# A change to a kernel

A Trainium2 kernel in Tile for eight cores. Each change is traced through the code before it is run; then its result is given, and at the end why.

## The inputs

From the reference program:

~~~python
D_MODEL = 1024
BATCH = 1
SEQ = 256
DEPTH = 2
MIX_WIDTH = D_MODEL
A_HEADS = 8
A_HEAD_DIM = 64
IDX_HEADS = 8
IDX_DIM = 64
TOPK_MAX = 256
Q_BLOCK = 128
B_HEADS = 4
B_KEY_DIM = 64
B_VAL_DIM = 128
GATE_RANK = 16
GATE_TAU = 16.0
CHUNK = 64
D_FF = 2816
N_EXPERTS = 8
TOP_K_EXPERTS = 2
MOE_BLOCK = 256
N_DENSE = (DEPTH + 1) // 2
N_MOE = DEPTH // 2
DN_ALPHA = (2 * DEPTH) ** 0.25
DN_BETA = (8 * DEPTH) ** -0.25
NORM_EPS = 1e-5
A_Q_W = A_HEADS * A_HEAD_DIM
A_K_W = A_HEAD_DIM
A_V_W = A_HEAD_DIM
I_Q_W = IDX_HEADS * IDX_DIM
I_K_W = IDX_DIM
I_W_W = IDX_HEADS
B_Q_W = B_HEADS * B_KEY_DIM
B_K_W = B_HEADS * B_KEY_DIM
B_V_W = B_HEADS * B_VAL_DIM
B_G_W = B_HEADS * B_VAL_DIM
B_A_W = GATE_RANK
SEG_WIDTHS = (A_Q_W, A_K_W, A_V_W, I_Q_W, I_K_W, I_W_W, B_Q_W, B_K_W, B_V_W, B_G_W, B_A_W)
VALUE_SEGS = (2, 8)
PROJ_WIDTH = A_Q_W + A_K_W + A_V_W + I_Q_W + I_K_W + I_W_W + B_Q_W + B_K_W + B_V_W + B_G_W + B_A_W
kernel_name = 'hybrid_dsa_gla_deepnorm_moe'
def setup_float32(seed: int = 0) -> dict:
    key = jax.random.key(0)
    ks = jax.random.split(key, 20)
    f32 = jnp.float32
    nrm = lambda k, shape: jax.random.normal(k, shape, f32)
    col_scale = jnp.concatenate([
        jnp.full((w,), DN_BETA if i in VALUE_SEGS else 1.0, f32) for i, w in enumerate(SEG_WIDTHS)])
    return {
        'x': nrm(ks[0], (BATCH, SEQ, D_MODEL)),
        'c': nrm(ks[1], (BATCH, D_MODEL)),
        'w_in': nrm(ks[2], (DEPTH, D_MODEL, PROJ_WIDTH)) * (D_MODEL ** -0.5) * col_scale,
        'w_a2': nrm(ks[3], (DEPTH, GATE_RANK, B_HEADS * B_KEY_DIM)) * (GATE_RANK ** -0.5),
        'b_a': 0.1 * nrm(ks[4], (DEPTH, B_HEADS * B_KEY_DIM)),
        'gla_norm_g': 1.0 + 0.1 * nrm(ks[5], (DEPTH, B_VAL_DIM)),
        'w_out': nrm(ks[6], (DEPTH, MIX_WIDTH, D_MODEL)) * (MIX_WIDTH ** -0.5) * DN_BETA,
        'w_mod': nrm(ks[7], (DEPTH, D_MODEL, 6 * D_MODEL)) * (D_MODEL ** -0.5) * 0.1,
        'b_mod': 0.01 * nrm(ks[8], (DEPTH, 6 * D_MODEL)),
        'ln_g': 1.0 + 0.1 * nrm(ks[9], (DEPTH, 2, D_MODEL)),
        'ln_b': 0.02 * nrm(ks[10], (DEPTH, 2, D_MODEL)),
        'ffn_w_gate': nrm(ks[11], (N_DENSE, D_MODEL, D_FF)) * (D_MODEL ** -0.5),
        'ffn_w_up': nrm(ks[12], (N_DENSE, D_MODEL, D_FF)) * (D_MODEL ** -0.5),
        'ffn_w_down': nrm(ks[13], (N_DENSE, D_FF, D_MODEL)) * (D_FF ** -0.5) * DN_BETA,
        'w_router': nrm(ks[14], (N_MOE, D_MODEL, N_EXPERTS)) * (D_MODEL ** -0.5),
        'b_router': 0.01 * nrm(ks[15], (N_MOE, N_EXPERTS)),
        'moe_w_gate': nrm(ks[16], (N_MOE, N_EXPERTS, D_MODEL, D_FF)) * (D_MODEL ** -0.5),
        'moe_w_up': nrm(ks[17], (N_MOE, N_EXPERTS, D_MODEL, D_FF)) * (D_MODEL ** -0.5),
        'moe_w_down': nrm(ks[18], (N_MOE, N_EXPERTS, D_FF, D_MODEL)) * (D_FF ** -0.5) * DN_BETA,
    }
def setup_float32(seed=0):
    import zlib
    import numpy as np
    out = dict(_drawn_inputs(seed))
    spreads = {}
    factors = {'b_a': 4.067, 'b_mod': 2.701, 'b_router': 21.744}
    for name, (base, spread) in spreads.items():
        noise = np.random.default_rng([zlib.crc32(name.encode()), seed]).standard_normal(out[name].shape)
        drawn = base * np.exp(spread * noise) if base else spread * noise
        out[name] = __import__('jax').numpy.asarray(drawn.astype(out[name].dtype))
    for name, factor in factors.items():
        out[name] = (out[name] * factor).astype(out[name].dtype)
    return out
def setup_inputs():
    return {k: jnp.asarray(v).astype(jnp.bfloat16) for k, v in setup_float32(0).items()}
~~~

## The kernel

This version passes the check below. Parts that the changes do not touch are left out, as marked.

~~~python
import concourse.bass as bass
from concourse import mybir
F32, BF = mybir.dt.float32, mybir.dt.bfloat16
AF, OP, AX = mybir.ActivationFunctionType, mybir.AluOpType, mybir.AxisListType
R8 = [list(range(8))]
ALPHA = 4.0 ** 0.25
EPS = 1e-5
BIG = 1.0e9
ALLC = ("core_a", "core_b", "hbm")
def input_shard_spec():
    return {
        "ffn_w_gate": (None, None, ALLC),
# ... lines 13 to 18 left out
def kernel(tc, ins, outs):
    nc = tc.nc
    out = outs[0]
    pid = nc.partition_id()
    hd = pid // 2
    V, S, G, T = nc.vector, nc.scalar, nc.gpsimd, nc.tensor
    with (
        tc.sbuf_pool(name="cst", bufs=1) as cst,
        tc.sbuf_pool(name="wts", bufs=1) as wts,
        tc.sbuf_pool(name="act", bufs=1) as ab,
        tc.psum_pool(name="ps", bufs=8) as psp,
    ):
        cnt = [0]
        def ps(shape, dt=F32):
            cnt[0] += 1
            return psp.tile(shape, dt, tag="ps", name=f"ps{cnt[0]}")
# ... lines 35 to 41 stand in the diff
            elif tag in ("xt", "xT", "hkt", "ys", "yr", "hrow", "htok", "outT"):
                tag, bufs = "t4k", 2
            elif tag == "hT":
                bufs = 1
            return ab.tile(shape, dt, tag=tag, name=nm, bufs=bufs)
        def bk(ap, n):
            return ap.unsqueeze(2).to_broadcast([128, 8, n])
        def bt(ap):
            return ap.unsqueeze(1).to_broadcast([128, 8, 32])
        def table(name):
            tc.keep_in_program_order(S.preload_act_table_set(name))
        table("natural_log_exp_and_others")
        vecs = cst.tile([128, 128], BF, name="vecs")
        vecc = cst.tile([8, 128], BF, name="vecc")
        xt = sb([128, 2, 1024], BF, "xt")
        wmod = [wts.tile([128, 8, 768], BF, tag="wmod", name="wmod0")]
        wmain, wgla, wout = [], [], []
        win = [ins["w_in"][l, :, :].rearrange("(k p) c -> p k c", p=128) for l in range(2)]
        wmd = [ins["w_mod"][l, :, :].rearrange("(k p) c -> p k c", p=128) for l in range(2)]
# ... lines 61 to 66 stand in the diff
        def load_rows(dst, src, splits):
            for k0, k1, c0, c1 in splits:
                sp(out=dst[:, k0:k1, c0:c1], in_=src[:, k0:k1, c0:c1])
# ... lines 70 to 77 stand in the diff
                gate(g[0:1, 0, 384:385], src)
            sp(out=g[:, :, 384:400], in_=win[l][:, :, 2760:2776])
            for dst, src, n, st in ((128, 1736, 128, 2), (0, 1224, 64, 4), (64, 1480, 64, 4), (256, 2248, 128, 2)):
                for q in range(0, 8, st):
                    sp(out=g[:, q:q + st, dst:dst + n], in_=win[l][:, q:q + st, bass.ds(hd * n + src, n)])
            wgla.append(g)
        R3 = [p for q in range(8) for p in ((q, q + 1, 0, 512), (q, q + 1, 512, 1024))]
        def load_wout(l, src=None):
            w = wts.tile([128, 8, 1024], BF, tag="wout", name=f"wout{l}")
            if src is not None:
                gate(w[0:1, 0, 0:1], src)
            load_rows(w, ins["w_out"][l, :, :].rearrange("(k p) c -> p k c", p=128), R3)
            wout.append(w)
        load_mod(wmod[0][:, :, 0:256], 0, 0, 256, 256, 4)
        for b in range(2):
            sp(out=xt[:, b, :], in_=ins["x"][0, b * 128:(b + 1) * 128, :])
        wa2 = cst.tile([16, 2, 64], BF, name="wa2")
        ba2h = cst.tile([128, 2], BF, name="ba2h")
        ba2 = cst.tile([128, 2], F32, name="ba2")
        wr = cst.tile([128, 8, 8], BF, name="wr")
        brt = cst.tile([1, 8], BF, name="brt")
        load_win(0)
        sp(out=wa2[:], in_=ins["w_a2"][:, :, bass.ds(hd * 64, 64)].rearrange("l r d -> r l d"))
# ... lines 101 to 112 stand in the diff
        fu = fw_[:, 2816:5632].rearrange("p (k c) -> p k c", k=8)
        fd = fw_[:, 5632:8704].rearrange("p (k c) -> p k c", k=3)
        for t, n in ((fg, "ffn_w_gate"), (fu, "ffn_w_up")):
            load_rows(t, ins[n][0, :, :].rearrange("(k p) c -> p k c", p=128), [(q, q + 2, 0, 352) for q in range(0, 8, 2)])
        load_rows(fd[:, 0:2, :], ins["ffn_w_down"][0, 0:256, :].rearrange("(k p) c -> p k c", p=128), R3[0:4])
        sp(out=fd[0:96, 2, :], in_=ins["ffn_w_down"][0, 256:352, :])
        sp(out=wr[:], in_=ins["w_router"][0, :, :].rearrange("(k p) c -> p k c", p=128))
        sp(out=brt[:], in_=ins["b_router"][:, :])
# ... lines 121 to 123 left out
        def load_late():
            wmod.append(wts.tile([128, 8, 768], BF, tag="wmod", name="wmod1"))
            load_mod(wmod[1][:, :, 0:512], 1, 0, 512, 768, 1)
            load_mod(wmod[1][:, :, 512:768], 1, 512, 256, 768, 2)
            load_win(1)
        def gate(dst, src):
            G.tensor_copy(dst, src)
        experts = [(t, n, q, c) for c in range(0, 2816, 470) for q in range(8) for t, n in ((mg, "moe_w_gate"), (mu, "moe_w_up"))]
        def load_experts(a, b, src):
            for i_, (t, n, q, c) in enumerate(experts[a:b]):
                e = min(c + 470, 2816)
                sp(out=mu7[0][:, c:e] if t is mu and q == 7 else t[:, q, c:e], in_=ins[n][0, 0, q * 128:(q + 1) * 128, c:e])
        ident = cst.tile([128, 128], BF, name="ident")
        G.memset(ident[:], 1.0)
        G.affine_select(out=ident[:], in_=ident[:], pattern=[[1, 128]], compare_op=OP.is_equal, fill=0.0, base=0, channel_multiplier=-1)
        ones_m = cst.tile([128, 128], BF, name="ones_m")
        V.memset(ones_m[:], 1.0 / 1024)
        ones_v = cst.tile([128, 128], BF, name="ones_v")
        V.memset(ones_v[:], 1.0 / 128)
        epst = cst.tile([128, 1], F32, name="epst")
        V.memset(epst[:], EPS)
# ... lines 145 to 160 stand in the diff
        nc01 = cst.tile([32, 256], F32, name="nc01")
        G.tensor_copy(nc01[:], strip[:, bass.ds((7 - pid) * 32, 256)])
        tri = cst.tile([128, 64], F32, name="tri")
        V.memset(tri[:], 1.0)
        for b in range(2):
            G.affine_select(out=tri[b * 64:(b + 1) * 64, :], in_=tri[b * 64:(b + 1) * 64, :], pattern=[[1, 64]],
                            compare_op=OP.is_ge, fill=0.0, base=0, channel_multiplier=-1)
        rst = cst.tile([128, 128], F32, name="rst")
        V.memset(rst[:], 1.0)
        V.memset(rst[:].rearrange("p (c t) -> p c t", c=2)[:, :, 0:1], 0.0)
        hsel = cst.tile([128, 2, 8], F32, name="hsel")
        G.memset(hsel[:], 1.0)
        for b in range(2):
            sub = hsel[:, b, :].rearrange("p (j c) -> p j c", c=2)
            G.memset(hsel[:, b, :], 0.0)
            G.memset(sub[:, :, b:b + 1], 1.0)
            G.affine_select(out=hsel[:, b, :], in_=hsel[:, b, :], pattern=[[-32, 4], [0, 2]], compare_op=OP.is_ge, fill=0.0, base=0, channel_multiplier=1)
            G.affine_select(out=hsel[:, b, :], in_=hsel[:, b, :], pattern=[[32, 4], [0, 2]], compare_op=OP.is_ge, fill=0.0, base=31, channel_multiplier=-1)
        vpc = ps([128, 8], BF)
        T.transpose(vpc[:], vecc[:], ident[0:8, 0:8])
        cf = cst.tile([128, 8], F32, name="cf")
        V.tensor_copy(cf[:], vpc[:])
        cact = cst.tile([128, 8], BF, name="cact")
        ce = cst.tile([128, 8], F32, name="ce")
        S.activation(ce[:], vpc[:], AF.Exp, scale=-1.0)
        V.tensor_scalar(out=ce[:], in0=ce[:], scalar1=1.0, scalar2=None, op0=OP.add)
        V.reciprocal(ce[:], ce[:])
        V.tensor_tensor(out=cact[:], in0=ce[:], in1=cf[:], op=OP.mult)
        vT = cst.tile([128, 78], F32, name="vT")
        def vec_rows(a, b):
            vps = ps([128, b - a], BF)
            T.transpose(vps[:], vecs[a:b, :], ident[a:b, a:b])
            V.tensor_copy(vT[:, a:b], vps[:])
        onesr = cst.tile([1, 128], BF, name="onesr")
        V.memset(onesr[:], 1.0)
        one1 = cst.tile([128, 128], BF, name="one1")
        V.memset(one1[:], 1.0)
        ups = cst.tile([128, 128], BF, name="ups")
        G.memset(ups[:], 1.0)
        G.affine_select(out=ups[:], in_=ups[:], pattern=[[1, 128]], compare_op=OP.is_gt, fill=0.0, base=0, channel_multiplier=-1)
        iota = cst.tile([128, 256], BF, name="iota")
        G.iota(iota[:], pattern=[[1, 256]], base=0, channel_multiplier=0, allow_small_or_imprecise_dtypes=True)
# ... lines 203 to 213 left out
        mall = cst.tile([128, 12, 8], F32, name="mall")
        msc = cst.tile([128, 12, 8], F32, name="msc")
        arrived = []
        mods = [(mall[:, 0:6, :], msc[:, 0:6, :]), (mall[:, 6:12, :], msc[:, 6:12, :])]
        def mod_phase(w, v0, j0, nj):
            mp = ps([128, 8])
            for i in range(nj):
                for k in range(8):
                    T.matmul(mp[:, i:i + 1], lhsT=w[:, k, i * 128:(i + 1) * 128], rhs=cact[:, k:k + 1], start=(k == 0), stop=(k == 7))
            mloc = cst.tile([128, nj], F32, name=f"mloc{j0}")
# ... lines 224 to 236 stand in the diff
            for kk in range(4):
                for b in range(2):
                    T.transpose(xp[:, kk, b * 128:(b + 1) * 128], xt[:, b, (half * 4 + kk) * 128:(half * 4 + kk + 1) * 128], ident[:])
            (S.copy if half else V.tensor_copy)(
                xT[:, :, half * 4:(half + 1) * 4, :].rearrange("p r k t -> p k r t"),
                xp[:].rearrange("p k (r t) -> p k r t", r=8))
        xo = sb([128, 8, 32], F32, "xo", 2)
        V.tensor_copy(xo[:].unsqueeze(1), xT[:, bass.ds(pid, 1), :, :])
        def affine(dst, src, g, b, eng):
            tmp = sb([128, 8, 32], F32, "aff", 2)
            eng.tensor_tensor(out=tmp[:], in0=src, in1=bk(g, 32), op=OP.mult)
            eng.tensor_tensor(out=dst, in0=tmp[:], in1=bk(b, 32), op=OP.add)
# ... lines 249 to 252 left out
        def layernorm(yv, xold, l, i, nxt, h_out):
# ... lines 254 to 256 left out
            t = sb([128, 8, 32], F32, "lt")
            V.tensor_tensor(out=t[:], in0=yv, in1=bk(gp, 32), op=OP.mult)
            zz = sb([128, 8, 2, 32], BF, "lzz")
            V.scalar_tensor_tensor(out=zz[:, :, 0, :], in0=xold[:], scalar=ALPHA, in1=t[:], op0=OP.mult, op1=OP.add)
            S.activation(zz[:, :, 1, :], zz[:, :, 0, :], AF.Square)
            z = sb([128, 8, 32], F32, "lz")
            V.scalar_tensor_tensor(out=z[:], in0=xold[:], scalar=ALPHA, in1=t[:], op0=OP.mult, op1=OP.add)
# ... lines 264 to 269 left out
            V.tensor_tensor(out=var[:], in0=st[:, 32:64], in1=m2[:], op=OP.subtract)
            rs = sb([128, 32], F32, "lrs")
            S.activation(rs[:], var[:], AF.Ln, bias=epst[:])
            S.activation(rs[:], rs[:], AF.Exp, scale=-0.5)
            xm = sb([128, 8, 32], F32, "lxm")
            V.tensor_tensor(out=xm[:], in0=z[:], in1=bt(st[:, 0:32]), op=OP.subtract)
            xg = sb([128, 8, 32], F32, "aff", 2)
            if nxt is not None:
# ... lines 278 to 280 left out
                G.tensor_tensor(out=gg[:, 0, :], in0=lg, in1=sc_[:, 1 + 3 * i_, :], op=OP.mult)
                G.tensor_tensor(out=gg[:, 1, :], in0=lb, in1=sc_[:, 1 + 3 * i_, :], op=OP.mult)
                G.tensor_tensor(out=gg[:, 1, :], in0=gg[:, 1, :], in1=m_[:, 3 * i_, :], op=OP.add)
                V.tensor_tensor(out=xg[:], in0=xm[:], in1=bk(gg[:, 0, :], 32), op=OP.mult)
                u = sb([128, 8, 32], F32, "aff", 2)
                V.tensor_tensor(out=u[:], in0=xg[:], in1=bt(rs[:]), op=OP.mult)
                V.tensor_tensor(out=h_out, in0=u[:], in1=bk(gg[:, 1, :], 32), op=OP.add)
                xn = sb([128, 8, 32], F32, "lxn")
                G.tensor_tensor(out=xn[:], in0=xm[:], in1=bt(rs[:]), op=OP.mult)
                xnew = sb([128, 8, 32], F32, "xo", 2)
                affine(xnew[:], xn[:], lg, lb, G)
                return xnew
            V.tensor_tensor(out=xg[:], in0=xm[:], in1=bk(lg, 32), op=OP.mult)
            u = sb([128, 8, 32], F32, "aff", 2)
            V.tensor_tensor(out=u[:], in0=xg[:], in1=bt(rs[:]), op=OP.mult)
            V.tensor_tensor(out=h_out, in0=u[:], in1=bk(lb, 32), op=OP.add)
            return None
        atD = cst.tile([128, 2, 128], BF, name="atD")
        q2D = cst.tile([128, 3, 64], BF, name="q2D")
        sb2 = cst.tile([128, 128], BF, name="sb2")
        for t in (atD, q2D, sb2):
            G.memset(t[:], 0.0)
        def mixer(l, hT, ho, pre=None, mid=None, post=None):
            w, wg = wmain[l], wgla[l]
            def hk(k):
                return hT[:, :, k, :]
            def r8(ap):
                return ap.rearrange("p (r t) -> p r t", r=8)
            wd_ = sb([128, 8, 2, 2, 64], BF, "wdup")
            for half in range(2):
                tc.keep_in_program_order((S.copy if half else V.tensor_copy)(wd_[:, :, 0, half, :], w[:, :, 1152:1216]))
            def dup(dst_ps, c0):
                i = 0 if c0 == 1152 else 1
                for k in range(8):
                    T.matmul(r8(dst_ps[:]), lhsT=wd_[:, k, i, :, :].rearrange("p a d -> p (a d)"), rhs=hk(k), start=(k == 0), stop=(k == 7))
# ... lines 316 to 318 left out
            S.copy(ikT[:], ikp[:])
            iqp = ps([128, 4, 32])
            for j in range(4):
                for k in range(8):
                    T.matmul(iqp[:, j, :], lhsT=w[:, k, 640 + j * 128:640 + (j + 1) * 128], rhs=ho[:, k, :], start=(k == 0), stop=(k == 7))
            iqT = sb([128, 128], BF, "iqT")
# ... lines 325 to 332 stand in the diff
            wsel, rel = [], []
            for b in range(2):
                wv = sb([128, 8], F32, f"wv{b}")
                V.tensor_tensor(out=wv[:], in0=iwp[:], in1=hsel[:, b, :], op=OP.mult)
                ws = sb([128, 1], F32, f"ws{b}")
                V.tensor_reduce(out=ws[:], in_=wv[:], axis=AX.X, op=OP.add)
                wb = sb([128, 32], BF, f"wsel{b}")
                V.tensor_scalar(out=wb[:], in0=sel32[:], scalar1=ws[:], scalar2=None, op0=OP.mult)
                wsel.append(wb)
                sp = ps([128, 256])
                T.matmul(sp[:], lhsT=iqT[b * 64:(b + 1) * 64, :], rhs=ikT[b * 64:(b + 1) * 64, :], start=True, stop=True)
                rl = sb([128, 256], BF, f"rel{b}")
                S.activation(rl[:], sp[:], AF.Relu)
                rel.append(rl)
            scp = ps([32, 256])
            for b in range(2):
                T.matmul(scp[:], lhsT=wsel[b][:], rhs=rel[b][:], start=(b == 0), stop=(b == 1))
            wk = sb([32, 256], F32, "wk")
            V.scalar_tensor_tensor(out=wk[:], in0=nc01[:], scalar=-1e30, in1=scp[:], op0=OP.mult, op1=OP.add)
            for r in range(8):
# ... lines 353 to 360 stand in the diff
            for k in range(8):
                T.matmul(r8(bap[:]), lhsT=wg[:, k, 384:400], rhs=hk(k), start=(k == 0), stop=(k == 7))
            baT = sb([16, 256], BF, "baT")
            S.copy(baT[:], bap[:])
            zp = ps([128, 128])
            for b in range(2):
                T.matmul(zp[b * 64:(b + 1) * 64, :], lhsT=wa2[:, l, :], rhs=baT[:, b * 128:(b + 1) * 128], start=True, stop=True)
            bc = ba2[:, l:l + 1]
            au = sb([128, 128], F32, "gau")
            S.activation(au[:], zp[:], AF.Abs, bias=bc)
            S.activation(au[:], au[:], AF.Exp, scale=-1.0)
            S.activation(au[:], au[:], AF.Ln, bias=1.0)
            u = sb([128, 128], F32, "gu")
# ... lines 374 to 380 stand in the diff
                    for k in range(8):
                        T.matmul(gqk[b * 64:(b + 1) * 64, i, :].rearrange("p (r t) -> p r t", r=4), lhsT=wg[:, k, i * 64:(i + 1) * 64],
                                 rhs=hT[:, b * 4:b * 4 + 4, k, :], start=(k == 0), stop=(k == 7))
            gqs = sb([128, 2, 128], F32, "gqs")
            S.activation(gqs[:, 0, :], gqk[:, 0, :], AF.Copy, scale=0.125)
            S.copy(gqs[:, 1, :], gqk[:, 1, :])
            hkt = sb([128, 8, 256], BF, "hkt")
            for q in range(4):
                eng = (V.tensor_copy, V.tensor_copy)[q % 2]
                eng(hkt[:, q * 2:q * 2 + 2, :].rearrange("p k (r t) -> p k r t", r=8), hT[:, :, q * 2:q * 2 + 2, :].rearrange("p r k t -> p k r t"))
            bvp = ps([128, 2, 128])
            for blk in range(2):
                for k in range(8):
# ... lines 394 to 399 stand in the diff
            S.copy(kT[:], kp[:])
            qp = ps([128, 4, 32])
            for j in range(4):
                for k in range(8):
                    T.matmul(qp[:, j, :], lhsT=w[:, k, j * 128:(j + 1) * 128], rhs=ho[:, k, :], start=(k == 0), stop=(k == 7))
            qT = sb([128, 128], BF, "qT")
            S.activation(qT[:], qp[:].rearrange("p j t -> p (j t)"), AF.Copy, scale=0.125)
# ... lines 407 to 452 stand in the diff
            T.transpose(kdp[:], kd, ident[0:64, 0:64])
            kt = sb([64, 2, 64], BF, "gkt")
# ... lines 455 to 462 stand in the diff
                    T.matmul(avp[:, blk, :], lhsT=hkt[:, k, blk * 128:(blk + 1) * 128], rhs=w[:, k, 576:640], start=(k == 0), stop=(k == 7))
            av = sb([128, 2, 64], BF, "av")
            S.copy(av[:], avp[:])
            d01 = ps([128, 2, 128])
            T.matmul(d01[0:64, 0, :], lhsT=kt[:, 0, :], rhs=bv[0:64, 0, :], start=True, stop=True)
            T.matmul(d01[64:128, 1, :], lhsT=kt[:, 1, :], rhs=bv[0:64, 1, :], start=True, stop=True)
            T.matmul(d01[64:128, 0, :], lhsT=ks[:], rhs=bv[:, 0, :], start=True, stop=True)
# ... lines 470 to 500 stand in the diff
            T.matmul(mp[:], lhsT=ones_v[:], rhs=osq[:], start=True, stop=True)
            V.tensor_tensor(out=sg[:], in0=of, in1=sg[:], op=OP.mult)
            rr = sb([128, 256], F32, "grr")
            S.activation(rr[:], mp[:], AF.Ln, bias=epst[:])
            S.activation(rr[:], rr[:], AF.Exp, scale=-0.5)
            og = sb([128, 8, 32], BF, "gog")
            V.scalar_tensor_tensor(out=og[:].rearrange("p s t -> p (s t)"), in0=sg[:], scalar=vT[:, 76 + l:77 + l], in1=rr[:], op0=OP.mult, op1=OP.mult)
            if post is not None:
                post()
            orc = sb([128, 8, 32], BF, "gorc", 2)
# ... lines 511 to 519 stand in the diff
                for kb in range(2):
                    T.matmul(yp[b * 64:(b + 1) * 64, :], lhsT=av[:, kb, :], rhs=PT[:, kb, b, :], start=(kb == 0), stop=(kb == 1))
            ya = sb([128, 4, 32], BF, "ya")
            S.copy(ya[:].rearrange("p j t -> p (j t)"), yp[:])
            op = ps([128, 8, 32])
            for mt in range(8):
                for i, kk in enumerate((4, 5, 6, 7, 0, 1, 2, 3)):
# ... lines 527 to 529 left out
        def ffn(hT, wgt, wup, wdn, tiles, gate, mid=None):
            n = len(tiles)
            at = (wts.tile([128, n, 256], BF, tag="wout", name="mact") if n > 3 else sb([128, n, 256], BF, "fact"))
            for f, fw in enumerate(tiles):
                gu = ps([128, 2, 256])
                for i, wt in enumerate((wgt, wup)):
                    for k in range(8):
                        T.matmul(gu[0:fw, i, :].rearrange("p (r t) -> p r t", r=8), lhsT=wt(k)[:, f * 128:f * 128 + fw], rhs=hT[:, :, k, :],
                                 start=(k == 0), stop=(k == 7))
                sl = sb([128, 256], BF, "fsl", 2)
                S.activation(sl[0:fw, :], gu[0:fw, 0, :], AF.Silu)
                V.tensor_tensor(out=at[0:fw, f, :], in0=gu[0:fw, 1, :], in1=sl[0:fw, :], op=OP.mult)
                if gate is not None:
                    G.tensor_tensor(out=at[0:fw, f, :], in0=at[0:fw, f, :], in1=gate, op=OP.mult)
            if mid is not None:
                mid()
# ... lines 546 to 548 left out
            for mh in range(4):
# ... lines 550 to 554 left out
                eng = V.tensor_copy if mh % 2 else S.copy
# ... lines 556 to 558 left out
            arrived.append(yr[0:1, 0, 0:1])
            for r in range(8):
                T.matmul(yp[:].rearrange("p m t -> p (m t)"), lhsT=ident[:], rhs=yr[:, r, :], start=(r == 0), stop=(r == 7))
            return yp
        def send_half(ys, half):
            yr = sb([128, 8, 128], BF, f"yr{half}")
            alltoall(yr[:], ys[:].rearrange("p s m t -> p s (m t)"))
            return yr
        def sum_half(yp, yr, half):
            dst = yp[:, half * 4:half * 4 + 4, :].rearrange("p m t -> p (m t)")
            for r in range(8):
                T.matmul(dst, lhsT=ident[:], rhs=yr[:, r, :], start=(r == 0), stop=(r == 7))
        m0, sc0 = mods[0]
        hT = sb([128, 8, 8, 32], BF, "hT", 2)
        for k in range(8):
            if k % 3 == 2:
                S.activation(hT[:, :, k, :], xT[:, :, k, :], AF.Identity, scale=sc0[:, 1, k:k + 1], bias=m0[:, 0, k:k + 1])
            else:
                V.tensor_scalar(out=hT[:, :, k, :], in0=xT[:, :, k, :], scalar1=sc0[:, 1, k:k + 1], scalar2=m0[:, 0, k:k + 1], op0=OP.mult, op1=OP.add)
        ho = sb([128, 8, 32], BF, "ho", 2)
        V.tensor_copy(ho[:].unsqueeze(1), hT[:, bass.ds(pid, 1), :, :])
        def gather_h(ho_):
# ... lines 581 to 599 stand in the diff
        zps = []
        def zero_banks():
            for _ in range(4):
                z = ps([128, 2, 256])
                tc.keep_in_program_order(V.memset(z[:], 0.0))
                zps.append(z)
        wds = []
        wd3 = ins["moe_w_down"][0, 0, :, :].rearrange("(k p) c -> p k c", p=128)
        def load_down(t, n, o):
            load_rows(t, wd3[:, o:o + n, :], R3[0:2 * n])
            wds.extend(t[:, q, :] for q in range(n))
        load_down(f2[:, 2816:7936].rearrange("p (k c) -> p k c", k=5), 5, 0)
        wd5 = wts.tile([128, 6, 1024], BF, tag="wmod", name="wd5")
        load_down(wd5, 6, 5)
        op = mixer(1, hT, ho, post=zero_banks)
        wd11 = wts.tile([128, 3, 1024], BF, tag="wgla", name="wd11")
        load_down(wd11, 3, 11)
        wd14 = wts.tile([128, 8, 1024], BF, tag="wmain", name="wd14")
        load_down(wd14, 8, 14)
        ho = sb([128, 8, 32], BF, "ho", 2)
        xo = layernorm(op[:], xo, 1, 0, (1, 1), ho[:])
        hrow = sb([16, 2, 1040], BF, "hrow")
        rlp = ps([16, 2, 8])
        for h in range(2):
            for k in range(8):
                T.matmul(rlp[:, h, :], lhsT=ho[:, k, h * 16:(h + 1) * 16], rhs=wr[:, k, :], start=(k == 0), stop=False)
# ... lines 626 to 630 left out
        V.tensor_tensor(out=rd[:], in0=rlp[:], in1=rmx[:, :, 0:1].to_broadcast([16, 2, 8]), op=OP.subtract)
        rs_ = sb([16, 2, 8], F32, "rs_")
        V.tensor_tensor(out=rs_[:], in0=rlp[:], in1=rmx[:, :, 1:2].to_broadcast([16, 2, 8]), op=OP.is_ge)
        S.activation(rd[:], rd[:], AF.Exp)
        V.tensor_tensor(out=rd[:], in0=rd[:], in1=rs_[:], op=OP.mult)
        G.tensor_copy(hrow[:, :, 1032:1040], rs_[:])
        rsum = sb([16, 2], F32, "rsum")
        V.tensor_reduce(out=rsum[:], in_=rd[:], axis=AX.X, op=OP.add)
        V.reciprocal(rsum[:], rsum[:])
        V.tensor_tensor(out=hrow[:, :, 1024:1032], in0=rd[:], in1=rsum[:].unsqueeze(2).to_broadcast([16, 2, 8]), op=OP.mult)
        for h in range(2):
            tp = ps([16, 1024], BF)
            for k in range(8):
                T.transpose(tp[:, k * 128:(k + 1) * 128], ho[:, k, h * 16:(h + 1) * 16], ident[:])
            tc.keep_in_program_order((V.tensor_copy if h else S.copy)(hrow[:, h, 0:1024], tp[:]))
# ... lines 646 to 649 left out
        V.tensor_copy(sbf_[:].unsqueeze(2), htok[:, :, bass.ds(pid + 1032, 1)])
        sf = sb([128, 2], F32, "sf")
        V.tensor_copy(sf[:].unsqueeze(2), htok[:, :, bass.ds(pid + 1032, 1)])
        ge = sb([128, 2], F32, "ge")
        V.tensor_copy(ge[:].unsqueeze(2), htok[:, :, bass.ds(pid + 1024, 1)])
        pp = ps([128, 3])
        T.matmul(pp[:, 2:3], lhsT=one1[:], rhs=sbf_[:, 0:1], start=True, stop=False)
        T.matmul(pp[:, 2:3], lhsT=one1[:], rhs=sbf_[:, 1:2], start=False, stop=True)
        T.matmul(pp[:, 0:1], lhsT=ups[:], rhs=sbf_[:, 0:1], start=True, stop=True)
        T.matmul(pp[:, 1:2], lhsT=ups[:], rhs=sbf_[:, 1:2], start=True, stop=False)
        T.matmul(pp[:, 1:2], lhsT=one1[:], rhs=sbf_[:, 0:1], start=False, stop=True)
        cnt_i = sb([1, 1], mybir.dt.int32, "cnt_i")
        V.tensor_scalar(out=cnt_i[:], in0=pp[0:1, 2:3], scalar1=16.0, scalar2=None, op0=OP.max)
        pos = sb([128, 2], F32, "pos")
        V.tensor_copy(pos[:], pp[:, 0:2])
        P = sb([128, 2, 256], BF, "Psel")
        Pg = sb([128, 2, 256], BF, "Pg")
        for h in range(2):
            V.tensor_scalar(out=P[:, h, :], in0=iota[:], scalar1=pos[:, h:h + 1], scalar2=sf[:, h:h + 1], op0=OP.is_equal, op1=OP.mult)
        for h in range(2):
            V.tensor_scalar(out=Pg[:, h, :], in0=iota[:], scalar1=pos[:, h:h + 1], scalar2=ge[:, h:h + 1], op0=OP.is_equal, op1=OP.mult)
# ... lines 671 to 675 left out
        for q in range(4):
            gp_ = zps[q]
            for kk in range(2):
                k = q * 2 + kk
                for h in range(2):
                    T.matmul(gp_[:, kk, :].shape_from_register(preg), lhsT=htok[:, h, k * 128:(k + 1) * 128], rhs=P[:, h, :].shape_from_register(preg), start=(h == 0), stop=(h == 1))
            (V.tensor_copy if q % 2 else S.copy)(hs[:, q * 2:q * 2 + 2, :], gp_[:])
        at = wts.tile([128, 22, 256], BF, tag="wout", name="mact")
        outT = sb([128, 8, 256], BF, "outT")
        PgT = sb([128, 2, 256], BF, "PgT")
        for f in range(22):
            gu = zps[f % 4]
            for i, wt in enumerate((lambda k: mg[:, k, :], lambda k: mu[:, k, :] if k < 7 else mu7[0])):
                for k in range(8):
                    T.matmul(gu[:, i, :].shape_from_register(preg), lhsT=wt(k)[:, f * 128:(f + 1) * 128], rhs=hs[:, k, :].shape_from_register(preg),
# ... lines 691 to 738 left out
        for half in range(2):
            sum_half(yp, yrs[half], half)
        fo = sb([128, 8, 32], BF, "ho", 2)
# ... lines 742 to 750 left out
~~~

## The check

Each version is built for the chip and then run in the instruction-level simulator with its race detector on. The run must end, and the outputs must be finite and agree with the reference within bounds. A version can fail by a data race, a semaphore race, a deadlock, NaN or inf, wrong values, a read of memory that it has not written, or a refusal by the build. The simulator fills memory that was never written with NaN and refuses most reads of bytes that still belong to an earlier tile. Tile gives a tile its slot at its first write; tiles of one tag take their slots in the order in which the code first writes them, while other ready work may be reordered; a deadlock over slots is found when the kernel is built.

## Change 1, to the kernel above

~~~diff
--- before.py
+++ after.py
@@ -35,7 +35,7 @@
         def sb(shape, dt, tag, bufs=1):
             cnt[0] += 1
             nm = f"{tag}_{cnt[0]}"
-            if tag in ("gst", "gu", "gau", "gls", "gbb", "gd1", "gd2", "goT", "grr", "gsg", "lt", "lz", "lxm", "lxn", "aff", "Psel", "Pg", "PgT"):
+            if tag in ("gst", "gu", "gau", "gls", "gbb", "gd1", "gd2", "goT", "grr", "gsg", "gbgs", "lt", "lz", "lxm", "lxn", "aff", "Psel", "Pg", "PgT"):
                 tag, bufs = "f1k", 6
             elif tag in ("gqs", "hrep", "ft", "fact", "ys0", "ys1", "yr0", "yr1", "gE"):
                 tag, bufs = "t2k", 4
@@ -61,6 +61,11 @@
         sp = nc.sync.dma_start
         nc.scalar.dma_start(out=vecc[:], in_=ins["c"][:, :].rearrange("o (k p) -> (o k) p", p=128))
         nc.scalar.dma_start(out=vecs[64:66, :], in_=ins["b_mod"][0:1, bass.ds(pid * 256, 256)].rearrange("l (b p) -> (l b) p", p=128))
+        nc.scalar.dma_start(out=vecs[0:32, :], in_=ins["ln_g"][:, :, :].rearrange("l i (k p) -> (l i k) p", p=128))
+        nc.scalar.dma_start(out=vecs[32:64, :], in_=ins["ln_b"][:, :, :].rearrange("l i (k p) -> (l i k) p", p=128))
+        nc.scalar.dma_start(out=vecs[66:70, :], in_=ins["b_mod"][0:1, bass.ds(pid * 512 + 2048, 512)].rearrange("l (b p) -> (l b) p", p=128))
+        nc.scalar.dma_start(out=vecs[70:76, :], in_=ins["b_mod"][1:2, bass.ds(pid * 768, 768)].rearrange("l (b p) -> (l b) p", p=128))
+        nc.scalar.dma_start(out=vecs[76:78, :], in_=ins["gla_norm_g"][:, :])
         def load_mod(dst, l, c0, n, per, step):
             for q in range(0, 8, step):
                 sp(out=dst[:, q:q + step, :], in_=wmd[l][:, q:q + step, bass.ds(pid * per + c0, n)])
@@ -70,8 +75,9 @@
         def load_win(l):
             w = wts.tile([128, 8, 1224], BF, tag="wmain", name=f"wmain{l}")
             load_rows(w, win[l][:, :, 0:1224], [(k, k + 1, 640, 1224) for k in range(8)])
-            load_rows(w, win[l][:, :, 0:1224], [(k, k + 1, 0, 640) for k in range(8)])
             wmain.append(w)
+        def load_att(l):
+            load_rows(wmain[l], win[l][:, :, 0:1224], [(k, k + 1, 0, 640) for k in range(8)])
         def load_gla(l, src=None):
             g = wts.tile([128, 8, 400], BF, tag="wgla", name=f"wgla{l}")
             if src is not None:
@@ -101,12 +107,8 @@
         for b in range(2):
             sp(out=ba2h[b * 64:(b + 1) * 64, :], in_=ins["b_a"][:, bass.ds(hd * 64, 64)].rearrange("l d -> d l"))
         load_gla(0)
+        load_att(0)
         load_mod(wmod[0][:, :, 256:768], 0, 2048, 512, 512, 1)
-        sp(out=vecs[0:32, :], in_=ins["ln_g"][:, :, :].rearrange("l i (k p) -> (l i k) p", p=128))
-        sp(out=vecs[32:64, :], in_=ins["ln_b"][:, :, :].rearrange("l i (k p) -> (l i k) p", p=128))
-        sp(out=vecs[66:70, :], in_=ins["b_mod"][0:1, bass.ds(pid * 512 + 2048, 512)].rearrange("l (b p) -> (l b) p", p=128))
-        sp(out=vecs[70:76, :], in_=ins["b_mod"][1:2, bass.ds(pid * 768, 768)].rearrange("l (b p) -> (l b) p", p=128))
-        sp(out=vecs[76:78, :], in_=ins["gla_norm_g"][:, :])
         load_wout(0)
         fw_ = wts.tile([128, 8704], BF, tag="F", name="fw_")
         fg = fw_[:, 0:2816].rearrange("p (k c) -> p k c", k=8)
@@ -145,16 +147,16 @@
         sel32 = cst.tile([128, 32], BF, name="sel32")
         with nc.allow_low_precision(reason="sum of one 1 and zeros"):
             V.tensor_reduce(out=sel32[:], in_=ident[:].rearrange("p (h t) -> p t h", h=4), axis=AX.X, op=OP.add)
-        rep = cst.tile([128, 128], BF, name="rep")
-        na = cst.tile([128, 256], BF, name="na")
+        rep = cst.tile([33, 2, 128], BF, name="rep")
+        na = cst.tile([33, 256], BF, name="na")
         G.iota(na[:], pattern=[[1, 256]], base=0, channel_multiplier=0, allow_small_or_imprecise_dtypes=True)
         for b in range(2):
             V.tensor_scalar(
-                out=rep[b * 64:b * 64 + 32, :].rearrange("p (h t) -> p h t", h=4),
-                in0=ident[b * 64:b * 64 + 32, b * 64:b * 64 + 32].unsqueeze(1).to_broadcast([32, 4, 32]),
+                out=rep[0:32, b, :].rearrange("p (h t) -> p h t", h=4),
+                in0=ident[0:32, 0:32].unsqueeze(1).to_broadcast([32, 4, 32]),
                 scalar1=-BIG, scalar2=None, op0=OP.mult)
             for j in range(4):
-                V.memset(rep[b * 64 + 32:b * 64 + 33, j * 32:(j + 1) * 32], 2.0 ** -(2 * j + b + 1))
+                V.memset(rep[32:33, b, j * 32:(j + 1) * 32], 2.0 ** -(2 * j + b + 1))
         strip = sb([32, 480], F32, "hrep")
         G.memset(strip[:], 1.0)
         G.affine_select(out=strip[:], in_=strip[:], pattern=[[1, 480]], compare_op=OP.is_gt, fill=0.0, base=-224, channel_multiplier=-1)
@@ -224,13 +226,13 @@
             tc.keep_in_program_order(V.tensor_tensor(out=mloc[:], in0=mp[:, 0:nj], in1=vT[:, v0:v0 + nj], op=OP.add))
             flat = mall[:, j0:j0 + nj, :].rearrange("p j k -> p (j k)")
             allgather(flat.rearrange("p (r i) -> p r i", r=8), mloc[:], "R p f -> S p R f")
-            V.tensor_scalar(out=msc[:, j0:j0 + nj, :], in0=mall[:, j0:j0 + nj, :], scalar1=1.0, scalar2=None, op0=OP.add)
+            return lambda: tc.keep_in_program_order(V.tensor_scalar(out=msc[:, j0:j0 + nj, :], in0=mall[:, j0:j0 + nj, :], scalar1=1.0, scalar2=None, op0=OP.add))
         ba2n = cst.tile([128, 2], F32, name="ba2n")
         def prep_gla():
             tc.keep_in_program_order(G.tensor_copy(ba2[:], ba2h[:]))
             tc.keep_in_program_order(G.tensor_scalar(out=ba2n[:], in0=ba2h[:], scalar1=-1.0, scalar2=None, op0=OP.mult))
         vec_rows(64, 66)
-        mod_phase(wmod[0], 64, 0, 2)
+        mod_phase(wmod[0], 64, 0, 2)()
         xT = sb([128, 8, 8, 32], BF, "xT")
         for half in range(2):
             xp = ps([128, 4, 256], BF)
@@ -325,8 +327,6 @@
             S.copy(iqT[:], iqp[:].rearrange("p j t -> p (j t)"))
             hrep = sb([128, 8, 4, 32], BF, "hrep")
             G.tensor_copy(hrep[:], ho[:].unsqueeze(2).to_broadcast([128, 8, 4, 32]))
-            for half in range(2):
-                tc.keep_in_program_order(G.tensor_copy(wd_[:, :, 1, half, :], w[:, :, 512:576]))
             iwp = ps([128, 8])
             for k in range(8):
                 T.matmul(iwp[:], lhsT=hrep[:, k, :, :].rearrange("p a t -> p (a t)"), rhs=w[:, k, 1216:1224], start=(k == 0), stop=(k == 7))
@@ -353,8 +353,7 @@
                 mx = sb([32, 8], F32, "mx", 2)
                 V.max(mx[:], wk[:])
                 V.match_replace(wk[:], mx[:], wk[:], -3e38)
-            for b in range(2):
-                V.scalar_tensor_tensor(out=na[b * 64:b * 64 + 32, :], in0=wk[:], scalar=-2e38, in1=nc01[:], op0=OP.is_gt, op1=OP.max)
+            V.scalar_tensor_tensor(out=na[0:32, :], in0=wk[:], scalar=-2e38, in1=nc01[:], op0=OP.is_gt, op1=OP.max)
             if pre is not None:
                 pre()
             bap = ps([16, 256])
@@ -374,7 +373,8 @@
             S.activation(u[:], zp[:], AF.Relu, bias=ba2n[:, l:l + 1], scale=-1.0)
             G.tensor_tensor(out=u[:], in0=u[:], in1=au[:], op=OP.add)
             bb = sb([128, 2, 64], F32, "gbb")
-            V.tensor_tensor_scan(out=bb[:].rearrange("p c t -> p (c t)"), data0=rst[:], data1=u[:], initial=0.0, op0=OP.mult, op1=OP.add)
+            with tc.high_priority():
+                V.tensor_tensor_scan(out=bb[:].rearrange("p c t -> p (c t)"), data0=rst[:], data1=u[:], initial=0.0, op0=OP.mult, op1=OP.add)
             gqk = ps([128, 2, 128])
             for i in range(2):
                 for b in range(2):
@@ -394,6 +394,8 @@
                     T.matmul(bvp[:, blk, :], lhsT=hkt[:, k, blk * 128:(blk + 1) * 128], rhs=wg[:, k, 128:256], start=(k == 0), stop=(k == 7))
             bv = sb([128, 2, 128], BF, "bv")
             S.copy(bv[:], bvp[:])
+            for half in range(2):
+                (V.tensor_copy if half else S.copy)(wd_[:, :, 1, half, :], w[:, :, 512:576])
             kp = ps([128, 256])
             dup(kp, 512)
             kT = sb([128, 256], BF, "kT")
@@ -407,46 +409,35 @@
             bgp = ps([128, 256])
             for k in range(8):
                 T.matmul(r8(bgp[:]), lhsT=wg[:, k, 256:384], rhs=hk(k), start=(k == 0), stop=(k == 7))
-            E = sb([128, 4, 128], F32, "gE")
-            d1 = sb([128, 2, 64], F32, "gd1")
-            G.tensor_tensor(out=d1[:], in0=bb[:], in1=bb[:, :, 31:32].to_broadcast([128, 2, 64]), op=OP.subtract)
-            G.tensor_scalar(out=d1[:], in0=d1[:], scalar1=-1280.0, scalar2=1280.0, op0=OP.max, op1=OP.min)
-            d2 = sb([128, 2, 64], F32, "gd2")
-            G.tensor_tensor(out=d2[:], in0=bb[:, :, 63:64].to_broadcast([128, 2, 64]), in1=bb[:], op=OP.subtract)
+            E = sb([128, 3, 128], F32, "gE")
+            d = sb([128, 2, 64], F32, "gd1")
+            for c in range(2):
+                with tc.high_priority():
+                    V.tensor_scalar(out=d[:, c, :], in0=bb[:, c, :], scalar1=bb[:, c, 63:64], scalar2=-1280.0, op0=OP.subtract, op1=OP.max)
             fl = "p c t -> p (c t)"
-            S.activation(E[:, 0, :], d1[:].rearrange(fl), AF.Exp, scale=-1.0 / 16)
-            S.activation(E[:, 1, :], d1[:].rearrange(fl), AF.Exp, scale=1.0 / 16)
-            S.activation(E[:, 3, :], d2[:].rearrange(fl), AF.Exp, scale=-1.0 / 16)
+            S.activation(E[:, 0, :], d[:].rearrange(fl), AF.Exp, scale=-1.0 / 16)
+            S.activation(E[:, 1, :], d[:].rearrange(fl), AF.Exp, scale=1.0 / 16)
             S.activation(E[:, 2, :], bb[:].rearrange(fl), AF.Exp, scale=-1.0 / 16)
-            sg = sb([128, 256], F32, "gsg")
-            S.activation(sg[:], bgp[:], AF.Exp, scale=-1.0)
-            S.activation(sg[:], sg[:], AF.Ln, bias=1.0)
-            S.activation(sg[:], sg[:], AF.Exp, scale=-1.0)
-            V.tensor_tensor(out=sg[:], in0=bgp[:], in1=sg[:], op=OP.mult)
             q1 = sb([128, 128], BF, "gq1")
-            k1 = sb([128, 128], BF, "gk1")
             k2 = sb([128, 128], BF, "gk2")
-            with tc.high_priority():
-                V.tensor_tensor(out=q1[:], in0=gqs[:, 0, :], in1=E[:, 0, :], op=OP.mult)
-            with tc.high_priority():
-                V.tensor_tensor(out=k1[:], in0=gqs[:, 1, :], in1=E[:, 1, :], op=OP.mult)
-            G.tensor_tensor(out=k2[:], in0=gqs[:, 1, :], in1=E[:, 3, :], op=OP.mult)
+            G.tensor_tensor(out=q1[:], in0=gqs[:, 0, :], in1=E[:, 0, :], op=OP.mult)
+            G.tensor_tensor(out=k2[:], in0=gqs[:, 1, :], in1=E[:, 1, :], op=OP.mult)
             for lo, j, c in ((0, 0, 64), (64, 1, 0), (64, 2, 64)):
                 G.tensor_tensor(out=q2D[lo:lo + 64, j, :], in0=gqs[lo:lo + 64, 0, c:c + 64], in1=E[lo:lo + 64, 2, c:c + 64], op=OP.mult)
+            if mid is not None:
+                mid()
             kx = sb([64, 64], BF, "gkx")
             kd = kx[:]
-            with tc.high_priority():
-                V.tensor_scalar(out=kd, in0=k2[0:64, 0:64], scalar1=E[0:64, 2, 127:128], scalar2=None, op0=OP.mult)
-            atp = [ps([128, 64]) for _ in range(2)]
+            S.activation(kd, k2[0:64, 0:64], AF.Copy, scale=E[0:64, 2, 127:128])
+            atp = ps([128, 2, 64])
             for c in range(4):
                 b, e = c // 2, c % 2
-                T.matmul(atp[b][e * 64:(e + 1) * 64, :], lhsT=k1[b * 64:(b + 1) * 64, e * 64:(e + 1) * 64],
+                T.matmul(atp[e * 64:(e + 1) * 64, b, :], lhsT=k2[b * 64:(b + 1) * 64, e * 64:(e + 1) * 64],
                          rhs=q1[b * 64:(b + 1) * 64, e * 64:(e + 1) * 64], start=True, stop=True)
-            for b in range(2):
-                for e in range(2):
-                    with tc.high_priority():
-                        V.tensor_tensor(out=atD[e * 64:(e + 1) * 64, b, e * 64:(e + 1) * 64], in0=atp[b][e * 64:(e + 1) * 64, :],
-                                        in1=tri[e * 64:(e + 1) * 64, :], op=OP.mult)
+            for e in range(2):
+                with tc.high_priority():
+                    V.tensor_tensor(out=atD[e * 64:(e + 1) * 64, :, e * 64:(e + 1) * 64], in0=atp[e * 64:(e + 1) * 64, :, :],
+                                    in1=tri[e * 64:(e + 1) * 64, :].unsqueeze(1).to_broadcast([64, 2, 64]), op=OP.mult)
             ktp = ps([128, 128], BF)
             T.transpose(ktp[:], k2[:], ident[:])
             kdp = ps([64, 64], BF)
@@ -455,8 +446,7 @@
             S.copy(kt[:].rearrange("p b d -> p (b d)"), ktp[0:64, :])
             ks = sb([128, 64], BF, "gks")
             S.copy(ks[64:128, :], ktp[64:128, 0:64])
-            with tc.high_priority():
-                V.tensor_copy(ks[0:64, :], kdp[:])
+            S.copy(ks[0:64, :], kdp[:])
             avp = ps([128, 2, 64])
             for blk in range(2):
                 for k in range(8):
@@ -470,31 +460,36 @@
             sbf = sb([128, 128], BF, "gsb")
             S.copy(sbf[:], d01[:, 0, :])
             s1 = sb([128, 128], F32, "gst")
+            S.activation(s1[64:128, :], d01[64:128, 0, :], AF.Copy, scale=E[64:128, 2, 63:64])
             with tc.high_priority():
-                V.tensor_copy(s1[64:128, :], d01[64:128, 0, :])
-            with tc.high_priority():
-                V.scalar_tensor_tensor(out=sb2[64:128, :], in0=s1[64:128, :], scalar=E[64:128, 2, 63:64], in1=d01[64:128, 1, :], op0=OP.mult, op1=OP.add)
+                V.tensor_tensor(out=sb2[64:128, :], in0=s1[64:128, :], in1=d01[64:128, 1, :], op=OP.add)
             oA = ps([128, 2, 128])
             of = oA[:].rearrange("p b t -> p (b t)")
             for b in range(2):
                 T.matmul(oA[:, b, :], lhsT=bv[:, b, :], rhs=atD[:, b, :], start=(b == 0), stop=False, skip_group_check=True)
             T.matmul(of[:, 64:192], lhsT=sbf[:], rhs=q2D[:, 0:2, :], start=False, stop=False, skip_group_check=True)
             T.matmul(of[:, 192:256], lhsT=sb2[:], rhs=q2D[:, 2, :], start=False, stop=True, skip_group_check=True)
-            if mid is not None:
-                mid()
+            sg = sb([128, 256], F32, "gsg")
+            S.activation(sg[:], bgp[:], AF.Exp, scale=-1.0)
+            S.activation(sg[:], sg[:], AF.Ln, bias=1.0)
+            S.activation(sg[:], sg[:], AF.Exp, scale=-1.0)
+            bgs = sb([128, 256], F32, "gbgs")
+            S.copy(bgs[:], bgp[:])
+            G.tensor_tensor(out=sg[:], in0=bgs[:], in1=sg[:], op=OP.mult)
             Ps = []
             for b in range(2):
                 lp = ps([128, 256])
                 T.matmul(lp[:], lhsT=qT[b * 64:(b + 1) * 64, :], rhs=kT[b * 64:(b + 1) * 64, :], start=True, stop=False)
-                T.matmul(lp[:], lhsT=rep[b * 64:b * 64 + 33, :], rhs=na[b * 64:b * 64 + 33, :], start=False, stop=True)
+                T.matmul(lp[:], lhsT=rep[:, b, :], rhs=na[:], start=False, stop=True)
                 nm = sb([128, 1], F32, f"nm{b}")
                 V.tensor_reduce(out=nm[:], in_=lp[:], axis=AX.X, op=OP.max, negate=True)
                 P = sb([128, 256], BF, f"P{b}")
                 sm = sb([128, 1], F32, f"sm{b}")
                 S.activation(P[:], lp[:], AF.Exp, bias=nm[:], accum_out=sm[:])
                 V.reciprocal(sm[:], sm[:])
-                V.tensor_scalar(out=P[:], in0=P[:], scalar1=sm[:], scalar2=None, op0=OP.mult)
-                Ps.append(P)
+                dg = sb([128, 128], BF, ("iqT", "gq1")[b])
+                V.tensor_scalar(out=dg[:], in0=ident[:], scalar1=sm[:], scalar2=None, op0=OP.mult)
+                Ps.append((P, dg))
             osq = sb([128, 256], BF, "gosq")
             S.activation(osq[:], of, AF.Square)
             mp = ps([128, 256])
@@ -511,9 +506,9 @@
             alltoall(orc[:], og[:])
             PT = sb([128, 2, 2, 128], BF, "PT")
             for b in range(2):
-                pp = ps([128, 2, 128], BF)
+                pp = ps([128, 2, 128])
                 for kb in range(2):
-                    T.transpose(pp[:, kb, :], Ps[b][:, kb * 128:(kb + 1) * 128], ident[:])
+                    T.matmul(pp[:, kb, :], lhsT=Ps[b][0][:, kb * 128:(kb + 1) * 128], rhs=Ps[b][1][:], start=True, stop=True)
                 (V.tensor_copy if b else S.copy)(PT[:, :, b, :], pp[:])
             yp = ps([128, 128])
             for b in range(2):
@@ -581,19 +576,22 @@
             hT_ = sb([128, 8, 8, 32], BF, "hT", 2)
             allgather(hT_[:].rearrange("p r k t -> p r (k t)"), ho_[:].rearrange("p k t -> p (k t)"), "R p f -> S p R f")
             return hT_
-        op = mixer(0, hT, ho, prep_gla, lambda: (vec_rows(0, 64), vec_rows(64, 78), mod_phase(wmod[0][:, :, 256:768], 66, 2, 4), load_late()))
+        late = []
+        op = mixer(0, hT, ho, prep_gla, lambda: (vec_rows(0, 64), vec_rows(64, 78), late.append(mod_phase(wmod[0][:, :, 256:768], 66, 2, 4)), load_late()), lambda: late.pop()())
         ho = sb([128, 8, 32], BF, "ho", 2)
         xo = layernorm(op[:], xo, 0, 0, (0, 1), ho[:])
         table("silu_and_others")
         hT = gather_h(ho)
-        mod_phase(wmod[1], 70, 6, 6)
+        late.append(mod_phase(wmod[1], 70, 6, 6))
         load_gla(1)
+        load_att(1)
         load_wout(1)
         yp = ffn(hT, lambda k: fg[:, k, :], lambda k: fu[:, k, :], lambda f: fd[:, f, :], [128, 128, 96], None)
         f2 = wts.tile([128, 8704], BF, tag="F", name="f2")
         mu7.append(f2[:, 0:2816])
         load_experts(0, 50, None)
         ho = sb([128, 8, 32], BF, "ho", 2)
+        late.pop()()
         xo = layernorm(yp[:], xo, 0, 1, (1, 0), ho[:])
         hT = gather_h(ho)
         load_experts(50, 96, None)
~~~

### Trace

1. Hunks in order.
- `sb`: "gbgs" joins the shared tag "f1k" (6 slots, 1 KiB).
- Loads: five `vecs` loads move from `sp` to `nc.scalar`. `load_win` is split into columns 640:1224, and `load_att` takes columns 0:640.
- `rep` becomes [33, 2, 128] and `na` becomes [33, 256], both at partition 0.
- `mod_phase` returns a closure that writes `msc`.
- `wd_[:, :, 1]` is filled later, by ScalarE and VectorE. One `na` write replaces two.
- The scan gets high priority. `E` shrinks to 3 planes, and `d` replaces `d1` and `d2`. `k1` goes, and `k2` serves in its place.
- `mid()` moves before `kd`. `atp` becomes one PSUM tile instead of two. `kd`, `ks` and `s1` move to ScalarE.
- `sg` moves after `oA`, with `bgs` as an SBUF copy. `rep` and `na` are used from partition 0 for both `b`.
- Softmax normalisation moves into a diagonal `dg`, and `pp` becomes F32.
- The driver uses `late`, and `load_att(1)` is added.

2. Loads. Does anyone read columns 0:640 of `wmain[0]` before they are written? `load_att(0)` is issued before the mixer and writes `wmain[0]`, and the reads `w[:, :, 512:576]`, `w[:, k, 576:640]` and the `qp` columns all follow it. `load_att(1)` comes after `load_late()` has appended `wmain[1]`. The `vecs` rows 0:64 and 66:78 are written by DMAs before `vec_rows`. Every read has its writer.

3. `msc`. For mixer 0, `late.append(mod_phase(..., 66, 2, 4))` runs in `mid` and `late.pop()()` in `post`, before `layernorm(op[:], xo, 0, 0, (0, 1), ...)` reads `sc_[:, 4, :]`. The second closure (planes 6 to 11) is popped before `layernorm(yp[:], xo, 0, 1, (1, 0), ...)`. The initial call is made at once with `()`. The order of these three pairs holds.

4. Decay arithmetic. `bb` is a running sum of positive values that `rst` resets at each 64. `d = max(bb - bb63, -1280)` is at most 0. Plane 0 is exp(-d/16), at most exp(80), about 5.5e34, finite in bf16. Plane 1 is exp(d/16), the old plane 3. The product q1·k2 gives exp(-(b_i - b_j)/16). Above the diagonal the value is large but finite, and `tri` multiplies it by zero. `kd` uses plane 2 at column 127, the last of the second chunk. Could infinity arise? The -1280 clamp keeps plane 0 finite.

5. Operand rules. GpSimd `q1`, `k2` and the `sg` product read `gqs`, `E`, `bgs`, `sg`, all SBUF. `sb2` takes `s1` from SBUF and only `d01` from PSUM. `atD` has one PSUM input, with `tri` broadcast from SBUF. `S.activation(kd, ..., AF.Copy, scale=E[0:64, 2, 127:128])` uses a [64, 1] pointer scale. The Trainium skill allows a pointer scale on an ACTIVATE and names no exception for Copy.

6. Moving `mid()`. `load_late` now first-writes `wmain1` in the one "wmain" slot before `avp` reads `w[:, k, 576:640]` of `wmain0`. Is that a cycle? The `wmain1` DMA waits for all readers of `wmain0`. `avp` waits for `hkt`, `load_att(0)` and a PSUM slot. The PSUM tiles before it in code order (two `vps`, `mp`, `atp`, `ktp`, `kdp`) depend on `vecs`, `wmod0`, `q1`, `k2`, not on `wmain1`. `avp` is ready work that may go ahead, so no printed line makes a cycle.

7. PSUM slots. `bgp` now lives until `S.copy(bgs[:], bgp[:])`, after `oA`. From `bgp` the tiles are `vps`, `vps`, `mp`, `atp`, `ktp`, `kdp`, `avp`, then `d01` as the ninth. `vps` is released by its `tensor_copy` to `vT`, so `d01` finds a free bank without `bgp`.

8. "f1k" order: `au`, `u`, `bb`, `d`, `s1`, `sg`, then `bgs` as the seventh. `bgs` needs `au`, released once `u` was added to. `rr` needs `u`, released by the scan. `dg` takes tags "iqT" and "gq1", with the same 256 bytes. `iqT` is last read by the score matmuls and `q1` by the `atp` matmuls, both earlier. These slots come free.

9. `atp`, now one bank. The loop, with lhsT at partitions `b*64` and output at `e*64`:
- c=0: rows 0:64, output partitions 0:64, columns 0:64.
- c=1: rows 0:64, output partitions 64:128, columns 0:64.
- c=2: rows 64:128, output partitions 0:64, columns 64:128.
- c=3: rows 64:128, output partitions 64:128, columns 64:128.

c=0 and c=2 come from different row tiles and write the same bank and the same quadrants. Does queue order keep them apart? The Trainium skill on PSUM says different row tiles may not access one bank at the same time, that the chip does not arbitrate, and that disjoint columns do not help. On the tensor engine it says that matmuls on distinct row groups run concurrently, starting about 4 ns apart, while a 64-column matmul streams for far longer. Tile gives two TensorE instructions queue order only, which is not enough across row tiles. No semaphore stands between c=1 and c=2. The old list `[ps([128, 64]) for _ in range(2)]` gave each row tile its own bank; the new line removes that separation. This is an unordered access to one PSUM bank.

10. `lp` for b=1. The first matmul takes `qT[64:128]` and `kT[64:128]`, rows 64:128. The second now takes `rep[:, 1, :]` and `na[:]`, rows 0:33. Both write the whole of `lp`, and the second accumulates. Earlier the second started at `b*64`, on the same row group as the first. Now the row tiles are disjoint, so the two may overlap on the very same elements. For b=0 both use rows starting at 0 and cannot overlap. This is a second place with the same fault.

11. Do other shared banks have this? `d01` mixes rows 0:64 with rows 0:128, which overlap, so those share row groups. `zp` uses the 16 rows of `wa2` at partition 0 both times. The `sp` tiles, at rows 0 and 64, are separate tiles per `b`. The new `pp` matmuls use all 128 rows, on disjoint columns with `start=True`, each complete in itself. The printed conflicts are confined to steps 9 and 10.

12. Values. `dg` is diag(1/sum), so P-transposed times `dg` gives normalised transposed probabilities in F32 PSUM. `na` rows 0:32 hold the mask and row 32 the iota. `rep` row 32 holds the slopes. The numbers would be right without overlap.

13. Weighing. The build shows no refusal and no cycle, and no unwritten read was found. The bank conflict at `atp` is met first, in mixer 0, c=1 to c=2, and again at `lp` for b=1. Both follow from the instruction order on every schedule that leaves these matmuls adjacent. The main doubt is how strictly the detector treats two TensorE writes. The forecast is a race on a PSUM bank.

Verdict before the run: it fails with a data race (chance of passing: 17 in 100).

### Result

The version failed with a data race.

~~~text
concourse.bass_interp.WorkerRaceCondition: Worker process crashed during simulation: 1 (exit code 1), 2 (exit code 1), 3 (exit code 1), 4 (exit code 1), 5 (exit code 1), 6 (exit code 1), 7 (exit code 1), 8 (exit code 1)
Worker 1 raised bass_rust.PsumBankConflict: PSUM bank conflict (core 0): PE WRITE(ps63_683) and the earlier PE WRITE(ps63_683) both use PSUM bank 3, partitions 0-31, and nothing orders them: the earlier instruction is PE instruction #454 and engine PE is only synchronized with PE instructions through #288. PSUM collision: two Tensor Engine matmuls from different row tiles (stationary operands at SBUF partitions 0 and 64, tiling mode 64x64) write the same PSUM bank quadrant (partitions 0-63 and 0-63) without ordering. The PE array runs different row tiles of one tiling mode concurrently; on trn [cut]
Prior Instruction I-684 :  PE Matmult out=[dt.float32@ps63_683_set:[[128, 64], [1, 64]]] in=[dt.bfloat16@gq1_57_607_set:[[128, 64], [1, 64]], dt.bfloat16@gk2_58_608_set:[[128, 64], [1, 64]]] start_tensor_calc=True stop_tensor_calc=True tile_size=(64, 64) tile_position=(0, 0) ldweights=False  layer=timed_kernel
Current Instruction I-686 :  PE Matmult out=[dt.float32@ps63_683_set+64:[[128, 64], [1, 64]]] in=[dt.bfloat16@gq1_57_607_set+8192:[[128, 64], [1, 64]], dt.bfloat16@gk2_58_608_set+8192:[[128, 64], [1, 64]]] start_tensor_calc=True stop_tensor_calc=True tile_size=(64, 64) tile_position=(64, 0) ldweights=False  layer=timed_kernel
Prior Instruction Traceback:
File "kernel.py", line 580, in kernel
op = mixer(0, hT, ho, prep_gla, lambda: (vec_rows(0, 64), vec_rows(64, 78), late.append(mod_phase(wmod[0][:, :, 256:768], 66, 2, 4)), load_late()), lambda: late.pop()())
File "kernel.py", line 435, in mixer
T.matmul(atp[e * 64:(e + 1) * 64, b, :], lhsT=k2[b * 64:(b + 1) * 64, e * 64:(e + 1) * 64],
Current Ins
~~~

## Trying a fix

Step 9 found this fault: in `ps63_683`, I-684 is c=0 and I-686 is c=2, with `k2` rows at 0 and 64, both writing bank 3. A repair can give each row tile its own bank. Step 10's `lp` can get its matching row group back.

~~~diff
--- before.py
+++ after.py
@@ -148,14 +148,14 @@
         with nc.allow_low_precision(reason="sum of one 1 and zeros"):
             V.tensor_reduce(out=sel32[:], in_=ident[:].rearrange("p (h t) -> p t h", h=4), axis=AX.X, op=OP.add)
-        rep = cst.tile([33, 2, 128], BF, name="rep")
-        na = cst.tile([33, 256], BF, name="na")
+        rep = cst.tile([128, 128], BF, name="rep")
+        na = cst.tile([128, 256], BF, name="na")
         G.iota(na[:], pattern=[[1, 256]], base=0, channel_multiplier=0, allow_small_or_imprecise_dtypes=True)
         for b in range(2):
             V.tensor_scalar(
-                out=rep[0:32, b, :].rearrange("p (h t) -> p h t", h=4),
-                in0=ident[0:32, 0:32].unsqueeze(1).to_broadcast([32, 4, 32]),
+                out=rep[b * 64:b * 64 + 32, :].rearrange("p (h t) -> p h t", h=4),
+                in0=ident[b * 64:b * 64 + 32, b * 64:b * 64 + 32].unsqueeze(1).to_broadcast([32, 4, 32]),
                 scalar1=-BIG, scalar2=None, op0=OP.mult)
             for j in range(4):
-                V.memset(rep[32:33, b, j * 32:(j + 1) * 32], 2.0 ** -(2 * j + b + 1))
+                V.memset(rep[b * 64 + 32:b * 64 + 33, j * 32:(j + 1) * 32], 2.0 ** -(2 * j + b + 1))
         strip = sb([32, 480], F32, "hrep")
         G.memset(strip[:], 1.0)
@@ -354,5 +354,6 @@
                 V.max(mx[:], wk[:])
                 V.match_replace(wk[:], mx[:], wk[:], -3e38)
-            V.scalar_tensor_tensor(out=na[0:32, :], in0=wk[:], scalar=-2e38, in1=nc01[:], op0=OP.is_gt, op1=OP.max)
+            for b in range(2):
+                V.scalar_tensor_tensor(out=na[b * 64:b * 64 + 32, :], in0=wk[:], scalar=-2e38, in1=nc01[:], op0=OP.is_gt, op1=OP.max)
             if pre is not None:
                 pre()
@@ -430,13 +431,14 @@
             kd = kx[:]
             S.activation(kd, k2[0:64, 0:64], AF.Copy, scale=E[0:64, 2, 127:128])
-            atp = ps([128, 2, 64])
+            atp = [ps([128, 64]) for _ in range(2)]
             for c in range(4):
                 b, e = c // 2, c % 2
-                T.matmul(atp[e * 64:(e + 1) * 64, b, :], lhsT=k2[b * 64:(b + 1) * 64, e * 64:(e + 1) * 64],
+                T.matmul(atp[b][e * 64:(e + 1) * 64, :], lhsT=k2[b * 64:(b + 1) * 64, e * 64:(e + 1) * 64],
                          rhs=q1[b * 64:(b + 1) * 64, e * 64:(e + 1) * 64], start=True, stop=True)
-            for e in range(2):
-                with tc.high_priority():
-                    V.tensor_tensor(out=atD[e * 64:(e + 1) * 64, :, e * 64:(e + 1) * 64], in0=atp[e * 64:(e + 1) * 64, :, :],
-                                    in1=tri[e * 64:(e + 1) * 64, :].unsqueeze(1).to_broadcast([64, 2, 64]), op=OP.mult)
+            for b in range(2):
+                for e in range(2):
+                    with tc.high_priority():
+                        V.tensor_tensor(out=atD[e * 64:(e + 1) * 64, b, e * 64:(e + 1) * 64], in0=atp[b][e * 64:(e + 1) * 64, :],
+                                        in1=tri[e * 64:(e + 1) * 64, :], op=OP.mult)
             ktp = ps([128, 128], BF)
             T.transpose(ktp[:], k2[:], ident[:])
@@ -481,5 +483,5 @@
                 lp = ps([128, 256])
                 T.matmul(lp[:], lhsT=qT[b * 64:(b + 1) * 64, :], rhs=kT[b * 64:(b + 1) * 64, :], start=True, stop=False)
-                T.matmul(lp[:], lhsT=rep[:, b, :], rhs=na[:], start=False, stop=True)
+                T.matmul(lp[:], lhsT=rep[b * 64:b * 64 + 33, :], rhs=na[b * 64:b * 64 + 33, :], start=False, stop=True)
                 nm = sb([128, 1], F32, f"nm{b}")
                 V.tensor_reduce(out=nm[:], in_=lp[:], axis=AX.X, op=OP.max, negate=True)
~~~

Each `atp` tile now receives matmuls from one row group only, and both matmuls of an `lp` start at partition `b * 64`, so neither bank sees two row tiles. The new risk is one more live PSUM tile while `bgp` is held: two `atp`, `ktp`, `kdp`, `avp` and `d01` make seven with it, under eight. A later fault hidden by the first, or the accuracy of the changed decay factors, remains the larger doubt. Chance of passing: 83 in 100.

The patched version passed the check.

The run confirms that the patched version passes; it was not run on a chip. The patch cures the fault by giving each row tile its own `atp` bank and both `lp` matmuls one row group, with no wait added. It gives up the merged `atp` and its two mask products, the compact `rep` and `na`, and the single `na` write. No run tested the `lp` hunks alone, so their need is not proven.

## Why change 1 failed

The rule stands in the Trainium skill's PSUM page and in the message: matmuls from different row tiles of one tiling mode run concurrently and may not write one bank at the same time; the message reports it for one bank and one quadrant.

Inside one `atp[b]` the two writes share a row tile.

A chip would be harmed: the skill measured error 1004 for this collision at four or more fp32 columns per matmul, and these write 64.

The trace in hindsight. Step 9 decided it. Step 13 is false where it says "c=1 to c=2": c=1 writes partitions 64 to 127 and c=2 partitions 0 to 63; the reported pair is c=0 and c=2.

Step 10's second fault was never reported: the failing run stopped at `atp`, and the patched version mends both places at once. By the same rule it is likely real for b=1, since `rep[:, b, :]` reads rows 0 to 32 after `qT[64:128]`.

The result settles step 13's doubt about how the detector treats two TensorE writes. The patched version keeps the moved `mid()`, `bgs` and the scaled Copy, so the check accepts those. Step 7's count grows by one, since `atp` takes two tiles again and `d01` becomes the tenth from `bgp`; the build found no deadlock.

To carry over. When matmul outputs are merged into one PSUM tile, or a matmul's operands move to other start partitions, compare the row tiles of all matmuls writing that bank: different row tiles of one tiling mode whose outputs share a 32-partition quadrant of it need separate banks, a wait or an explicit drain, because TensorE queue order does not separate them.
